# A change to a kernel

A Trainium2 kernel in raw Bass. Each change is traced through the code before it is run; then its result is given, and at the end why.

## The inputs

From the reference program:

~~~python
D_MODEL = 1024
BATCH = 1
SEQ = 128
DEPTH = 2
DEC_BATCH = 1
DEC_SEQ = 128
PAST_LEN = 128
GRID_W = 64
N_EVEN = (DEPTH + 1) // 2
N_ODD = DEPTH // 2
HEADS_A = 4
KEY_A = 128
VAL_A = (D_MODEL // 2) // HEADS_A
HGRN_CHUNK = 16
HEAD_DIM_B = 128
HEADS_B = (D_MODEL // 2) // HEAD_DIM_B
KV_HEADS_B = HEADS_B // 2
Q_BLOCK = 128
ROPE_BASE = 10000.0
HEADS_C = 4
KEY_C = D_MODEL // HEADS_C
VAL_C = 2 * KEY_C
RET_CHUNK = 128
N_GROUPS = 4
EXPERTS_PER_GROUP = 8
N_EXPERTS = N_GROUPS * EXPERTS_PER_GROUP
TOP_K_INNER = 2
D_EXPERT = D_MODEL // 4
EPS = 1e-6
EVEN_SPLITS = (HEADS_A * KEY_A, HEADS_A * VAL_A, HEADS_A * KEY_A, HEADS_A * KEY_A, HEADS_A * VAL_A,
               HEADS_B * HEAD_DIM_B, KV_HEADS_B * HEAD_DIM_B, KV_HEADS_B * HEAD_DIM_B)
EVEN_MIX = HEADS_A * VAL_A + HEADS_B * HEAD_DIM_B
ODD_SPLITS = (HEADS_C * KEY_C, HEADS_C * KEY_C, HEADS_C * VAL_C, HEADS_C * VAL_C)
ODD_MIX = HEADS_C * VAL_C
kernel_name = 'hybrid_flow_backbone_step'
~~~

The reference program's inputs, by name, type and shape:

~~~text
x_prompt: float32 [1, 128, 1024]
x_sample: float32 [1, 128, 1024]
cache_attn_k: float32 [1, 1, 128, 2, 128]
cache_attn_v: float32 [1, 1, 128, 2, 128]
state_hgrn: float32 [1, 1, 2, 4, 128, 128]
state_ret: float32 [1, 1, 2, 4, 256, 512]
c: float32 [1, 1024]
c_ctx: float32 [1024]
mod_w: float32 [2, 1024, 6144]
mod_b: float32 [2, 6144]
norm1_g: float32 [2, 1024]
norm2_g: float32 [2, 1024]
even_w_in: float32 [1, 1024, 3584]
even_w_out: float32 [1, 1024, 1024]
hgrn_lb_logits: float32 [3, 2, 512]
hgrn_norm_g: float32 [1, 4, 128]
attn_qn_g: float32 [1, 128]
attn_kn_g: float32 [1, 128]
odd_w_in: float32 [1, 1024, 6144]
odd_w_out: float32 [1, 2048, 1024]
ret_decay_logit: float32 [1, 2, 4]
ret_gn_g: float32 [1, 4, 512]
moe_w_group: float32 [2, 1024, 4]
moe_b_group: float32 [2, 4]
moe_w_expert: float32 [2, 1024, 32]
moe_b_expert: float32 [2, 32]
moe_w_gate: float32 [2, 32, 1024, 256]
moe_w_up: float32 [2, 32, 1024, 256]
moe_w_down: float32 [2, 32, 256, 1024]
final_norm_g: float32 [1024]
~~~

## The kernel

This version passes the check below. Parts that the changes do not touch are left out, as marked.

~~~python
from contextlib import ExitStack
import concourse.bass as bass
from concourse import mybir
from concourse.alu_op_type import AluOpType as ALU
ACT = mybir.ActivationFunctionType
AX = mybir.AxisListType.X
F32 = mybir.dt.float32
I32 = mybir.dt.int32
SIGMOID, SILU, EXP, LN, SQRT, SQUARE, COPY = (
    ACT.Sigmoid, ACT.Silu, ACT.Exp, ACT.Ln, ACT.Sqrt, ACT.Square, ACT.Copy)
P = 128
S = 2
# ... lines 13 to 70 left out
def backbone(nc, A, O):
    ctx = ExitStack()
    with ctx:
        def sb(name, shape, dt=F32):
            return ctx.enter_context(nc.sbuf_tensor(name, shape, dt))
        def sem(name):
            return ctx.enter_context(nc.semaphore(name))
# ... lines 78 to 163 left out
        LG = small[:, 80:88]
# ... lines 165 to 186 left out
        CNT = sb("CNT", [P, 2], I32)
        rbias = sb("rbias", [1, 2, NG + NE])
        landed = [sem(f"landed{i}") for i in range(RING)]
        used = sem("used")
        params_in = sem("params_in")
        x_in = sem("x_in")
        pad_clear = sem("pad_clear")
        bias_in = sem("bias_in")
        cast_done = sem("cast_done")
        c_sig = sem("c_sig")
        c_ready = sem("c_ready")
        mod_ready = sem("mod_ready")
        lb_t = sem("lb_t")
        lb_ready = sem("lb_ready")
        x_ready = sem("x_ready")
        first_gain_in = sem("first_gain_in")
        gain_in = sem("gain_in")
        gain_used = sem("gain_used")
        sq_ready = sem("sq_ready")
        std_ready = sem("std_ready")
        scale_done = sem("scale_done")
        scale_ready = sem("scale_ready")
        shift_done = sem("shift_done")
        prep_done = sem("prep_done")
# ... lines 211 to 217 stand in the diff
        gate_ready = sem("gate_ready")
        branch_done = sem("branch_done")
        in_free_a = sem("in_free_a")
        in_free_v = sem("in_free_v")
        f_ready = sem("f_ready")
        lf_ready = sem("lf_ready")
        key_ready = sem("key_ready")
        gs_ready = sem("gs_ready")
        half_done = sem("half_done")
        half_read = sem("half_read")
        lft_done = sem("lft_done")
        lft_ready = sem("lft_ready")
        cums_done = sem("cums_done")
        exps_ready = sem("exps_ready")
        qk_ready = sem("qk_ready")
        scores_done = sem("scores_done")
        k2_done = sem("k2_done")
        pt_ready = sem("pt_ready")
        k2_ready = sem("k2_ready")
        kv_done = sem("kv_done")
        states_ready = sem("states_ready")
        group_done = sem("group_done")
        state_out = sem("state_out")
        oa_std = sem("oa_std")
        oa_ready = sem("oa_ready")
        oat_done = sem("oat_done")
        mix_ready = sem("mix_ready")
        b_ss = sem("b_ss")
        b_std = sem("b_std")
        b_ready = sem("b_ready")
        bt_done = sem("bt_done")
        bt_ready = sem("bt_ready")
        bs_done = sem("bs_done")
        b_max = sem("b_max")
        b_exp = sem("b_exp")
        b_prob = sem("b_prob")
        bp_done = sem("bp_done")
        bp_ready = sem("bp_ready")
        bo_done = sem("bo_done")
# ... lines 257 to 263 stand in the diff
        ct_done = sem("ct_done")
        ct_ready = sem("ct_ready")
        cd_ready = sem("cd_ready")
        cs_done = sem("cs_done")
        cp_ready = sem("cp_ready")
        kd_ready = sem("kd_ready")
        co_done = sem("co_done")
        cstate_done = sem("cstate_done")
        sf_ready = sem("sf_ready")
        sf_out = [sem(f"sf_out{i}") for i in range(4)]
        c_std = sem("c_std")
        c_y = sem("c_y")
        c_scaled = sem("c_scaled")
        odd_half_done = sem("odd_half_done")
        odd_half_read = sem("odd_half_read")
        g_ready = sem("g_ready")
        cm_done = sem("cm_done")
        cm_ready = sem("cm_ready")
        gn_in = sem("gn_in")
        rw_in = sem("rw_in")
        logit_sum = sem("logit_sum")
        logit_read = sem("logit_read")
        logit_done = sem("logit_done")
        r_gexp_in = sem("r_gexp_in")
        r_gexp = sem("r_gexp")
# ... lines 289 to 318 left out
        class Steps:
            def __init__(self, eng, s):
                self.eng, self.sem, self.n = eng, s, 0
            def link(self, ins):
                self.mark(ins)
                self.wait()
            def mark(self, ins):
                ins.then_inc(self.sem, 1)
                self.n += 1
            def wait(self):
                self.eng.wait_ge(self.sem, self.n)
# ... lines 330 to 410 left out
        def _(pool):
# ... lines 412 to 423 left out
                pool.dma_start(rbias[:, l, NG:], A["moe_b_expert"][l:l + 1]).then_inc(cast_done, 16)
            pool.dma_start(small[:, 80:88], A["ret_decay_logit"][0].rearrange("a b -> (a b)").partition_broadcast(P))\
                .then_inc(cast_done, 16)
            def next_gain(n, src):
                pool.wait_ge(gain_used, n)
                pool.dma_start(gain[:, :], src.partition_broadcast(P)).then_inc(gain_in, 16)
            pool.wait_ge(h_ready, 2)
            pool.wait_ge(gain_used, 1)
            pool.dma_start(GNA, A["hgrn_norm_g"][0].rearrange("h v -> (h v)").partition_broadcast(P))\
                .then_inc(cast_done, 16)
            for d in range(2):
                pool.dma_start(S0A[:, d, :].rearrange("p (h v) -> p h v", h=HA),
                               A["state_hgrn"][0, 0, d].rearrange("h k v -> k h v")).then_inc(cast_done, 16)
            for d in range(2):
                pool.wait_ge(states_ready, d + 1)
                pool.dma_start(O["new_state_hgrn"][0, 0, d].rearrange("h k v -> k h v"),
                               ST[:, 3, :].rearrange("p (h v) -> p h v", h=HA)).then_inc(state_out, 16)
            pool.wait_ge(gs_ready, 1)
            next_gain(1, A["norm2_g"][0])
            pool.wait_ge(b_ready, 1)
            pool.dma_start(O["new_attn_k"][0, 0].rearrange("t h d -> t (h d)"),
                           QKV[:, 0, 4:6, :].rearrange("p a b -> p (a b)")).then_inc(out_sem, 16)
            pool.dma_start(O["new_attn_v"][0, 0].rearrange("t h d -> t (h d)"),
                           QKV[:, 0, 6:8, :].rearrange("p a b -> p (a b)")).then_inc(out_sem, 16)
            pool.wait_ge(out_sem, 32)
# ... lines 449 to 455 stand in the diff
                pool.wait_ge(sf_ready, n + 1)
                h, d, j = n // 4, (n // 2) % 2, n % 2
                pool.dma_start(O["new_state_ret"][0, 0, d, h, P * j:P * j + P, :], SF[:, n % 4, :])\
                    .then_inc(sf_out[n % 4], 16)
            for n in range(4):
                pool.wait_ge(sf_out[n], 16 * HC)
            next_gain(4, A["final_norm_g"])
            pool.wait_ge(h_ready, 10)
            pool.dma_start(O["y_prompt"][0], normed[:, 0, :]).then_inc(out_sem, 16)
            pool.dma_start(O["y_sample"][0], normed[:, 1, :]).then_inc(out_sem, 16)
            pool.wait_ge(out_sem, 64)
            pool.wait_ge(state_out, 32)
        @block.tensor
        def _(pe):
            def matmul(out, lhsT, rhs, start, stop, **kw):
                return nc.tensor.matmul(out, lhsT, rhs, start=start, stop=stop, skip_group_check=True, **kw)
            def mod_block(l, b, n, bank):
                if n >= 1:
                    pe.wait_ge(mod_ready, n)
                for q in range(2):
                    item = ("mod", l, b, q)
                    arrived(pe, item)
                    w = ring[:, slot(item), :].rearrange("p (k n) -> p k n", k=4)
                    for k in range(4):
                        for half in range(2):
                            g = 2 * (k % 2) + half
                            mm = matmul(PS[32 * g:32 * g + 32, bank, :], cpad[:, 4 * q + k, 2 - 2 * l:34 - 2 * l],
                                        w[:, k, BANK * half:BANK * half + BANK],
                                        start=(q == 0 and k < 2), stop=(q == 1 and k >= 2))
                    mm.then_inc(used, 1)
            def broadcast(bank, l, b):
                for s in range(S):
                    for half in range(2):
                        mm = matmul(PS[:, bank[s] + half, :], selb_c[:, l, s, half, :], modrow[:, b, :], True, True)
                return mm
            def keep_warm(k, bank):
                for _ in range(k):
                    matmul(PS[:, bank, :], ident, const[:, 0:BANK], True, True)
            def shifts(n, l, b):
                for s in range(S):
                    if s:
                        pe.wait_ge(x_ready, 2 * n - 1)
                    for half in range(2):
                        mm = matmul(PS[:, 4 + 2 * s + half, :], selb_c[:, l, s, half, :], modrow[:, b, :], True, True)
                    mm.then_inc(shift_done, 1)
                pe.wait_ge(x_ready, 2 * n)
                keep_warm(2, 1)
            def turn_h(n):
                for s in range(S):
                    pe.wait_ge(h_ready, 2 * n + s + 1)
                    for k in range(KT):
# ... lines 507 to 515 stand in the diff
                    pe.wait_ge(cast_done, 16 * 12)
                for k in range(KT):
                    matmul(PS[0:NG + NE, 4, P * s:P * s + P], RW[:, k, :], HT[:, k, P * s:P * s + P], k == 0, False)
                return matmul(PS[0:NG + NE, 4, P * s:P * s + P], rbias[:, l, :], cst("ones")[0:1, :], False, True)
            pe.wait_ge(params_in, 64)
            nc.tensor.transpose(PS[:, 1, 0:24], lbrow[:, :], ident[0:24, 0:24]).then_inc(lb_t, 1)
            pe.wait_ge(c_ready, 1)
            pe.wait_ge(pad_clear, 3)
            mod_block(0, 1, 0, 6)
            keep_warm(2, 4)
            pe.wait_ge(lb_ready, 1)
            pe.wait_ge(mod_ready, 1)
            broadcast((0, 2), 0, 1).then_inc(scale_done, 1)
            keep_warm(3, 4)
            mod_block(0, 0, 1, 6)
# ... lines 531 to 537 stand in the diff
                mod_block(l, b, 2 + len(MOD_LATE) - len(late) - 1, bank)
            for i, c in enumerate(EVEN_ORDER[:4]):
                item = ("even_in", c)
                bank = 2 * i
                if i == 3:
                    pe.wait_ge(mod_ready, 4)
                arrived(pe, item)
                w = ring[:, slot(item), :].rearrange("p (k n) -> p k n", k=KT)
                if c in (QA, ZF, ZB):
                    for h in range(HA):
                        for k in range(KT):
                            mm = matmul(PS[:, bank + h // 2, 256 * (h % 2):256 * (h % 2) + 256],
                                        w[:, k, P * h:P * h + P], HT[:, k, :], k == 0, k == KT - 1)
                else:
                    for s in range(S):
                        for k in range(KT):
                            mm = matmul(PS[:, bank + s, :], HT[:, k, P * s:P * s + P], w[:, k, :],
                                        k == 0, k == KT - 1)
                mm.then_inc(used, 1)
                if i in MOD_BANK:
                    if i == 3:
                        pe.wait_ge(in_free_a, 2)
                    late_mod(MOD_BANK[i])
            halves = [(c, s) for c in EVEN_ORDER[4:] for s in range(S)]
            def half_chunk():
# ... lines 563 to 689 left out
            def project_out(kind, chunks, src, n):
                l = n // 2
                broadcast((4, 6), l, 2).then_inc(gate_done, 1)
                for q in range(chunks):
                    if q == 1:
                        pe.wait_ge(gate_ready, n + 2)
                        broadcast((4, 6), l, 4).then_inc(scale_done, 1)
                    item = (kind, q)
                    arrived(pe, item)
                    w = ring[:, slot(item), :].rearrange("p (k n) -> p k n", k=4)
                    for k in range(4):
                        kk = 4 * q + k
                        for s in range(S):
                            for half in range(2):
                                mm = matmul(PS[:, 2 * s + half, :], src[:, kk, P * s:P * s + P],
                                            w[:, k, BANK * half:BANK * half + BANK],
                                            kk == 0, kk == 4 * chunks - 1)
                    mm.then_inc(used, 1)
                pe.wait_ge(scale_ready, 4 * l + 4)
                shifts(n + 1, l, 3)
                turn_h(n + 1)
            pe.wait_ge(mix_ready, 4)
            pe.wait_ge(mod_ready, 2 + len(MOD_LATE))
            project_out("even_out", 2, HT, 0)
# ... lines 714 to 720 stand in the diff
                    mm = nc.tensor.transpose(PS[:, 5, 256 + 64 * s:256 + 64 * s + NG + NE], LTS[:, P * s:P * s + P],
                                             ident[0:NG + NE, 0:NG + NE])
                mm.then_inc(logit_done, 1)
                prep = [(l, 5, s) for s in range(S)] + ([(1, 1, s) for s in range(S)] if l == 0 else [])
                def prepare(i):
                    l_, b, s = prep[i]
                    for half in range(2):
                        mm = matmul(PS[:, PREP_BANK[i] + half, :], selb_c[:, l_, s, half, :], modrow[:, b, :],
                                    True, True)
                    mm.then_inc(prep_done, 1)
                def start_zero(a):
                    if a + 1 < len(prep):
                        pe.wait_ge(prep_read, 4 * l + a + 2)
                    for half in range(2):
                        matmul(PS[:, 2 * a + half, :], zero, const[0:1, 0:BANK], True, False)
                for i in range(min(3, len(prep))):
                    prepare(i)
                pe.wait_ge(mask_ready, l + 1)
                matmul(PS[:, 5, 0:NE], cst("upper"), MASK[:, 0, :], True, True)
                matmul(PS[:, 5, 64:64 + NE], cst("ones"), MASK[:, 0, :], True, False)
                matmul(PS[:, 5, 64:64 + NE], cst("upper"), MASK[:, 1, :], False, True)
                matmul(PS[:, 5, 128:128 + NE], cst("ones"), MASK[:, 0, :], True, False)
                matmul(PS[:, 5, 128:128 + NE], cst("ones"), MASK[:, 1, :], False, True).then_inc(prefix_done, 1)
                start_zero(0)
                if len(prep) > 3:
# ... lines 746 to 779 left out
                def pair(p, par, first=False, last=False):
# ... lines 781 to 789 left out
                    pe.wait_ge(landed[sl[0]], p2 + lv[0])
                    gate_or_up(0, sl[0], par).then_inc(used, 1)
                    if first:
                        start_zero(1)
                    else:
                        pe.wait_ge(yg0_ready, t)
                        pe.wait_ge(yg1_ready, t)
                        pe.wait_ge(wselt_ready, t)
                        scatter(1 - par)
                    pe.wait_ge(landed[sl[1]], p2 + lv[1])
                    gate_or_up(1, sl[1], par).then_inc(used, 1)
                    if not last:
                        pe.wait_ge(sel_ready, p * 2 + (34 * l + 4))
                        gather(0, 1 - par).then_inc(gather0_done, 1)
                        pe.wait_ge(wsel_ready, p * 2 + (34 * l + 4))
                        pe.wait_ge(wselt_ready, t + 1)
                        turn_select(1 - par)
                    pe.wait_ge(act_ready, t + 1)
                    turn_act().then_inc(turn_done, 1)
                    if not last:
                        gather(1, 1 - par).then_inc(gather1_done, 1)
                        pe.wait_ge(xg0_ready, t + 2)
                    pe.wait_ge(actt_ready, t + 1)
                    pe.wait_ge(landed[sl[2]], p2 + lv[2])
                    down(0, sl[2]).then_inc(down0_done, 1)
# ... lines 815 to 824 stand in the diff
                with pe.Fori(0, NPAIR // 2 - 1) as i:
                    pair(i * 2 + 1, 1)
                    pair(i * 2 + 2, 0)
                pair(NPAIR - 1, 1, last=True)
                pe.wait_ge(yg0_ready, 16 * l + NPAIR)
                pe.wait_ge(yg1_ready, 16 * l + NPAIR)
                pe.wait_ge(wselt_ready, 16 * l + NPAIR)
                scatter(1)
                pe.wait_ge(count_ready, l + 1)
                most = pe.value_load(CNT[0:1, 0:1], min_val=0, max_val=S * P)
                with pe.If(most > CAP):
                    matmul(PS[:, 0, :], zero, const[0:1, 0:BANK], False, False).then_inc(ov["used"], 1)
                    matmul(PS[:, 1, :], zero, const[0:1, 0:BANK], False, False).then_inc(ov["scat"], 1)
                    with pe.Fori(0, ROUNDS - 1) as r:
                        with pe.Fori(0, NPAIR) as p:
                            t = r * NPAIR + p
                            pe.wait_ge(ov["sel"], t * 4 + 4)
                            pe.wait_ge(ov["yg"], t * 2 + 1)
                            gather(0, 0)
                            gather(1, 0)
                            turn_select(0).then_inc(ov["gath"], 1)
                            pe.wait_ge(ov["xg"], t * 3 + 3)
                            pe.wait_ge(ov["in0"], t * 16 + 16)
                            gate_or_up(0, 0, 0).then_inc(ov["used"], 1)
                            pe.wait_ge(ov["in1"], t * 16 + 16)
                            gate_or_up(1, 1, 0).then_inc(ov["used"], 1)
                            pe.wait_ge(ov["act"], t + 1)
                            turn_act().then_inc(ov["turn"], 1)
                            pe.wait_ge(ov["actt"], t + 1)
                            pe.wait_ge(ov["in2"], t * 16 + 16)
                            down(0, 2)
                            down(1, 2).then_inc(ov["used"], 1)
                            pe.wait_ge(ov["yg"], t * 2 + 3)
                            scatter(0).then_inc(ov["scat"], 1)
                matmul(PS[:, 3, :], zero, const[0:1, 0:BANK], False, True).then_inc(branch_done, 1)
# ... lines 860 to 866 stand in the diff
                if i >= 4:
                    pe.wait_ge(c_free_a, i - 3)
                    pe.wait_ge(c_free_v, i - 3)
                arrived(pe, item)
                w = ring[:, slot(item), :].rearrange("p (k n) -> p k n", k=KT)
                for s in range(S):
                    for k in range(KT):
                        mm = matmul(PS[:, bank + s, :], HT[:, k, P * s:P * s + P], w[:, k, :], k == 0, k == KT - 1)
                mm.then_inc(used, consumed)
            for c in range(5):
                odd_chunk(c, c)
            pe.wait_ge(c_free_a, 5)
            pe.wait_ge(c_free_v, 5)
            pe.wait_ge(c_dm, HC)
            pe.wait_ge(c_scaled, 1)
            def odd_half(c, s):
                n = ODD_HALVES.index((c, s))
                if n:
                    pe.wait_ge(odd_half_read, n)
                arrived(pe, ("odd_in", c))
                w = ring[:, slot(("odd_in", c)), :].rearrange("p (k n) -> p k n", k=KT)
                for k in range(KT):
                    mm = matmul(PS[:, 3, :], HT[:, k, P * s:P * s + P], w[:, k, :], k == 0, k == KT - 1)
                if s:
                    mm.then_inc(used, 3 if c == 11 else 1)
# ... lines 892 to 939 left out
                        pe.wait_ge(cm_ready, u - 1)
                    for j in range(4):
                        mm = nc.tensor.transpose(PS[:, u % 2, P * j:P * j + P],
                                                 VY[:, s, BANK * q + P * j:BANK * q + P * j + P], ident)
                    mm.then_inc(cm_done, 1)
            pe.wait_ge(cm_ready, 8)
            pe.wait_ge(c_y, 2 * HC)
            pe.wait_ge(odd_half_read, len(ODD_HALVES))
            pe.wait_ge(sf_ready, 16)
            project_out("odd_out", 4, MIXC, 2)
            moe(1)
        @block.scalar
        def _(act):
            st = Steps(act, a_step)
            A_ = nc.scalar.activation
            def norm(n):
                for s in range(S):
                    if n:
                        act.wait_ge(x_ready, 2 * n + s - 1)
                    else:
                        act.wait_ge(x_in, 32)
                    A_(squares[:, s, :], X[:, s, :], SQUARE, accum_out=sumsq[:, s:s + 1]).then_inc(sq_ready, 1)
                    act.wait_ge(sq_ready, 2 * n + s + 1)
                    A_(sumsq[:, s:s + 1], sumsq[:, s:s + 1], SQRT, scale=1.0 / D, bias=EPS_COL).then_inc(std_ready, 1)
            def evac_ht(n):
# ... lines 965 to 971 stand in the diff
                    A_(GATE[:, s, :], PS[:, 4 + 2 * s:6 + 2 * s, :].rearrange("p b n -> p (b n)"), COPY)\
                        .then_inc(gate_ready, 1)
            EPS_COL = small[:, 150:151]
            act.wait_ge(params_in, 64)
            act.wait_ge(pad_clear, 3)
            A_(csig, cvec[:, :, :], SIGMOID).then_inc(c_sig, 1)
            act.wait_ge(c_ready, 2)
            A_(lbtmp[:, :, :], lbtmp[:, :, :], EXP).then_inc(c_sig, 1)
            norm(0)
            act.wait_ge(params_in, 80)
            evac_ht(0)
            for i, c in enumerate(EVEN_ORDER[:4]):
                bank = 2 * i
                byhead = PS[:, bank:bank + 2, :].rearrange("p b n -> p (b n)").rearrange("p (h t) -> p h t", h=HA)
                act.wait_ge(used, AT[("even_in", c)] + 1)
                if c in (ZF, ZB):
                    d = 0 if c == ZF else 1
                    A_(LF[:, d, :, :], byhead, SIGMOID).then_inc(f_ready, 1)
                    A_(KEYT[:, d, :, :], byhead, SIGMOID, scale=-1.0).then_inc(in_free_a, 1)
                elif c == QA:
                    A_(SG[:, :, :], byhead, SIGMOID).then_inc(f_ready, 1)
                    for d in range(2):
                        act.wait_ge(key_ready, 2 * d + 1)
                        A_(LF[:, d, :, :], LF[:, d, :, :], LN).then_inc(lf_ready, 1)
                else:
# ... lines 997 to 1067 left out
            def moe(l):
                ov = OV[l]
                def prep(i, dst):
                    act.wait_ge(prep_done, 4 * l + i + 1)
                    A_(dst, PS[:, PREP_BANK[i]:PREP_BANK[i] + 2, :].rearrange("p b n -> p (b n)"), COPY).then_inc(prep_read, 1)
                act.wait_ge(r_gexp_in, l + 1)
                A_(G4[:, 1, :], G4[:, 1, :], EXP).then_inc(r_gexp, 1)
                prep(0, GATE[:, 0, :])
                prep(1, GATE[:, 1, :])
                act.wait_ge(r_exp_in, l + 1)
                A_(s1[:, 8:10], s1[:, 8:10], EXP).then_inc(r_exp, 1)
                if l == 0:
                    prep(2, GAIN[:, 0, :])
                    prep(3, GAIN[:, 1, :])
# ... lines 1082 to 1110 left out
                    A_(small[:, 152:153], EPS_COL, COPY).then_inc(ov["yg"], 1)
                    with act.Fori(0, ROUNDS - 1) as r:
                        with act.Fori(0, NPAIR) as p:
                            t = r * NPAIR + p
                            act.wait_ge(ov["gath"], t + 1)
                            xg_half(0, 0).then_inc(ov["xg"], 1)
                            xg_half(1, 0).then_inc(ov["xg"], 1)
                            wselt(0).then_inc(ov["xg"], 1)
                            act.wait_ge(ov["used"], t * 3 + 3)
                            A_(SILB, PS[:, 6, 0:FE], SILU).then_inc(ov["sil"], 1)
                            act.wait_ge(ov["turn"], t + 1)
                            A_(ACTT[:, :, :].rearrange("p j t -> p (j t)"), PS[:, 7, 0:256], COPY)\
                                .then_inc(ov["actt"], 1)
                            act.wait_ge(ov["used"], t * 3 + 4)
                            A_(YG[:, 0, :], PS[:, 4, :], COPY).then_inc(ov["yg"], 1)
                            A_(YG[:, 1, :], PS[:, 5, :], COPY).then_inc(ov["yg"], 1)
            norm(1)
            evac_ht(1)
            moe(0)
            norm(2)
            evac_ht(2)
            def evac_odd(c):
                bank = 2 * (c % 4)
                act.wait_ge(used, AT[("odd_in", c)] + 1)
                dst = QKc[:, 0, 512 * c:512 * c + 512] if c < 4 else VY[:, 0, 512 * (c - 4):512 * (c - 4) + 512]
# ... lines 1136 to 1145 stand in the diff
                    st.mark(A_(KDC[:, j:j + 1], powers_c[:, 2 + d:3 + d], EXP, scale=LG[:, j:j + 1]))
            for h in range(HC):
                if h:
                    act.wait_ge(c_dm, h)
                A_(LGP[:, 0, :], cst("relp"), EXP, scale=LG[:, h:h + 1]).then_inc(c_pow, 1)
                A_(LGP[:, 1, :], cst("relm"), EXP, scale=LG[:, HC + h:HC + h + 1]).then_inc(c_pow, 1)
            for c in range(2, 5):
                evac_odd(c)
            def read_half(c, s):
                n = ODD_HALVES.index((c, s))
                if s:
                    act.wait_ge(used, AT[("odd_in", c)] + 1)
                else:
                    act.wait_ge(odd_half_done, c - 4)
                if c < 8:
                    A_(VY[:, 0, VC * (c - 4):VC * (c - 3)], PS[:, 3, :], COPY).then_inc(odd_half_read, 1)
                else:
                    g = n - 6
                    if g:
                        act.wait_ge(g_ready, g)
                    A_(GB, PS[:, 3, :], SILU).then_inc(odd_half_read, 1)
            act.wait_ge(c_dm, HC)
            for s in range(S):
                for h in range(HC):
                    u = HC * s + h
# ... lines 1171 to 1174 left out
                    if s:
                        if h:
                            act.wait_ge(cd_ready, h)
                        A_(LGP[:, 0, :], cst("rowf"), EXP, scale=LG[:, h:h + 1]).then_inc(c_pow, 1)
                        A_(LGP[:, 1, :], cst("rowb"), EXP, scale=LG[:, HC + h:HC + h + 1]).then_inc(c_pow, 1)
# ... lines 1180 to 1208 left out
        def _(dve):
# ... lines 1210 to 1225 left out
                        .then_inc(scale_ready, 1)
                dve.wait_ge(scale_ready, 2 * n + 2)
                V.tensor_copy(small[:, 151:152], small[:, 150:151]).then_inc(gain_used, 1)
            def normalize(n, s, gains):
                dve.wait_ge(std_ready, 2 * n + s + 1)
                st.link(V.reciprocal(rstd[:, s:s + 1], sumsq[:, s:s + 1]))
                ins = V.scalar_tensor_tensor(out=normed[:, s, :], in0=X[:, s, :], scalar=rstd[:, s:s + 1], in1=gains,
                                             op0=ALU.mult, op1=ALU.mult)
                if n == 4:
                    ins.then_inc(h_ready, 1)
                else:
                    st.link(ins)
            def shift(n, s):
                dve.wait_ge(shift_done, 2 * n + s if n else 1)
                V.tensor_tensor(H[:, s, :, :].rearrange("t k p -> t p k"),
                                normed[:, s, :].rearrange("t (p k) -> t p k", k=KT),
                                PS[:, 4 + 2 * s:6 + 2 * s, :].rearrange("t b n -> t (b n)")
                                .rearrange("t (p k) -> t p k", k=KT), ALU.add).then_inc(h_ready, 1)
            def norm(n):
                dve.wait_ge(scale_ready, 2 * n + 2)
                for s in range(S):
                    normalize(n, s, GAIN[:, s, :])
                    shift(n, s)
            def evac_ht(n):
# ... lines 1250 to 1256 stand in the diff
                    dve.wait_ge(prep_read, 2 if n == 1 else 6)
                else:
                    dve.wait_ge(used, AT[("even_out", 1) if n == 0 else ("odd_out", 3)] + 1)
                    dve.wait_ge(gate_ready, n + 2)
                for s in range(S):
                    st.link(V.tensor_tensor(GATE[:, s, :], PS[:, 2 * s:2 * s + 2, :].rearrange("p b n -> p (b n)"),
                                            GATE[:, s, :], ALU.mult))
                    V.tensor_tensor(X[:, s, :], X[:, s, :], GATE[:, s, :], ALU.add).then_inc(x_ready, 1)
            V.memset(modrow[:, :, :].bitcast(mybir.dt.uint32), 0).then_inc(pad_clear, 1)
            V.memset(cpad[:, :, :], 0.0).then_inc(pad_clear, 1)
            V.memset(small[:, 150:151], EPS).then_inc(pad_clear, 1)
            dve.wait_ge(c_sig, 1)
            dve.wait_ge(pad_clear, 3)
            V.tensor_tensor(cpad[:, :, 2:2 + S], cvec[:, :, :].rearrange("p s k -> p k s"), csig.rearrange("p s k -> p k s"), ALU.mult).then_inc(c_ready, 1)
            dve.wait_ge(lb_t, 1)
            st.link(V.tensor_copy(lbcol[:, :, :].rearrange("p a b -> p (a b)"), PS[:, 1, 0:24]))
            st.link(V.tensor_tensor(lb[:, 0, :], lbcol[:, 0, :], lbcol[:, 1, :], ALU.max))
            st.link(V.tensor_tensor(lb[:, 0, :], lb[:, 0, :], lbcol[:, 2, :], ALU.max))
            for a in range(3):
                ins = V.tensor_tensor(lbtmp[:, a, :], lbcol[:, a, :], lb[:, 0, :], ALU.subtract)
                if a < 2:
                    st.mark(ins)
            st.wait()
            ins.then_inc(c_ready, 1)
# ... lines 1281 to 1300 left out
            for i, c in enumerate(EVEN_ORDER[:4]):
# ... lines 1302 to 1305 left out
                if c in (ZF, ZB):
                    d = 0 if c == ZF else 1
                    dve.wait_ge(f_ready, d + 1)
                    for h in range(HA):
# ... lines 1310 to 1312 left out
                        if h < HA - 1:
                            st.mark(ins)
                    ins.then_inc(key_ready, 1)
                    dve.wait_ge(in_free_a, i + 1)
                    for h in range(HA):
                        j = HA * d + h
                        ins = V.tensor_scalar(KEYT[:, d, h, :], KEYT[:, d, h, :], lb[:, 1, j:j + 1], None, ALU.mult)
                        if h < HA - 1:
                            st.mark(ins)
                    ins.then_inc(key_ready, 1)
                    st.wait()
# ... lines 1324 to 1336 left out
            def norm_qk(s):
                qk = QKV[:, s, 0:6, :]
                st.link(V.tensor_tensor(qk, qk, bcast(rsB[:, 6 * s:6 * s + 6].unsqueeze(2), [P, 6, P]), ALU.mult))
                st.mark(V.tensor_tensor(QKV[:, s, 0:4, :], QKV[:, s, 0:4, :],
# ... lines 1341 to 1343 left out
            def rope_qk(a, n):
# ... lines 1345 to 1347 left out
                st.mark(V.tensor_tensor(t[0], x1, c_, ALU.mult))
                st.mark(V.tensor_tensor(t[1], x2, s_, ALU.mult))
                st.mark(V.tensor_tensor(t[2], x2, c_, ALU.mult))
                st.link(V.tensor_tensor(t[3], x1, s_, ALU.mult))
                st.mark(V.tensor_tensor(x1, t[0], t[1], ALU.subtract))
                st.link(V.tensor_tensor(x2, t[2], t[3], ALU.add))
            def hgrn_out(s):
                dve.wait_ge(oa_std, s + 1)
                st.link(V.reciprocal(rsA[:, HA * s:HA * s + HA], ssA[:, HA * s:HA * s + HA]))
                for h in range(HA):
                    j = HA * s + h
                    gsv = GS[:, s, P * h:P * h + P]
                    ins = V.scalar_tensor_tensor(out=gsv, in0=PS[:, 6 + s, P * h:P * h + P], scalar=rsA[:, j:j + 1],
                                                 in1=gsv, op0=ALU.mult, op1=ALU.mult)
                    if h < HA - 1:
                        st.mark(ins)
                st.wait()
# ... lines 1365 to 1453 left out
            def moe(l):
# ... lines 1455 to 1465 left out
                st.mark(V.tensor_tensor(g4[0], lg4, gm, ALU.is_equal))
                V.tensor_tensor(g4[1], lg4, gm, ALU.subtract).then_inc(r_gexp_in, 1)
                st.wait()
# ... lines 1469 to 1473 left out
                st.mark(V.reciprocal(prob, gsum))
                lge = LGT[:, :, NG:].rearrange("p s (g e) -> p s g e", g=NG)
                for s in range(S):
                    st.mark(V.tensor_tensor(PRD[:, NG * s:NG * s + NG, :], lge[:, s, :, :],
                                            bcast(g4[0][:, s, :].unsqueeze(2), [P, NG, EG]), ALU.mult))
                st.wait()
                e8 = [E8[:, i, :].rearrange("p (s e) -> p s e", s=S) for i in range(8)]
                for s in range(S):
                    st.mark(V.tensor_reduce(e8[0][:, s, :], PRD[:, NG * s:NG * s + NG, :].rearrange("p g e -> p e g"),
                                            AX, ALU.add))
                st.wait()
                tie = bcast(cst("tie8").unsqueeze(1), [P, S, EG])
                def top(logits, m, hot):
                    st.link(V.tensor_reduce(m, logits, AX, ALU.max))
                    st.link(V.tensor_tensor(hot, logits, bcast(m.unsqueeze(2), [P, S, EG]), ALU.is_equal))
# ... lines 1489 to 1498 left out
                for s in range(S):
                    st.mark(V.tensor_tensor(MASK[:, s, :].rearrange("p (g e) -> p g e", g=NG),
                                            bcast(g4[0][:, s, :].unsqueeze(2), [P, NG, EG]),
                                            bcast(e8[6][:, s, :].unsqueeze(1), [P, NG, EG]), ALU.mult))
                st.wait()
# ... lines 1504 to 1510 left out
                st.mark(V.tensor_tensor(e8[4], e8[1], bcast(w1.unsqueeze(2), [P, S, EG]), ALU.mult))
                st.mark(V.tensor_tensor(e8[5], e8[3], bcast(w2.unsqueeze(2), [P, S, EG]), ALU.mult))
                st.wait()
                st.link(V.tensor_tensor(e8[4], e8[4], e8[5], ALU.add))
                st.mark(V.memset(CW[:, :, NE:], 0.0))
                st.mark(V.memset(POS[:, :, NE:], -1.0))
                for s in range(S):
                    gh = bcast(g4[0][:, s, :].unsqueeze(2), [P, NG, EG])
                    st.mark(V.tensor_tensor(CW[:, s, 0:NE].rearrange("p (g e) -> p g e", g=NG), gh,
                                            bcast(e8[4][:, s, :].unsqueeze(1), [P, NG, EG]), ALU.mult))
                st.wait()
# ... lines 1522 to 1529 left out
                def build(p, par, sel_sig, wsel_sig):
                    for s in range(S):
                        ins = V.tensor_tensor(
# ... lines 1533 to 1567 left out
                if l == 0:
                    dve.wait_ge(prep_read, 4)
# ... lines 1570 to 1607 left out
            def rope(part):
                x1, x2 = xq[:, 4 * part:4 * part + 4, 0:P], xq[:, 4 * part:4 * part + 4, P:2 * P]
                st.mark(V.tensor_tensor(tmp[:, 0, :, :], x1, c_, ALU.mult))
                st.mark(V.tensor_tensor(tmp[:, 1, :, :], x2, s_, ALU.mult))
                st.mark(V.tensor_tensor(tmp[:, 2, :, :], x2, c_, ALU.mult))
                st.link(V.tensor_tensor(tmp[:, 3, :, :], x1, s_, ALU.mult))
                st.mark(V.tensor_tensor(x1, tmp[:, 0, :, :], tmp[:, 1, :, :], ALU.subtract))
# ... lines 1615 to 1617 left out
            for h in range(HC):
                dve.wait_ge(c_pow, 2 * h + 2)
                st.mark(V.tensor_tensor(LGP[:, 0, :], LGP[:, 0, :], cst("ge"), ALU.mult))
# ... lines 1621 to 1642 left out
            dve.wait_ge(a_step, ACT_STEPS_KD)
            for s in range(S):
                for h in range(HC):
# ... lines 1646 to 1656 left out
                    if s:
                        dve.wait_ge(c_pow, 2 * HC + 2 * (h + 1))
                        for d in range(2):
                            ins = V.tensor_tensor(QD[:, 2 * d:2 * d + 2, :], TT[:, 0:2, :],
# ... lines 1661 to 1664 left out
                        c = HEAD_HALVES[u][1][0]
                        dve.wait_ge(used, AT[("odd_in", c)] + 1)
                        V.tensor_copy(VY[:, 1, VC * (c - 4):VC * (c - 3)], PS[:, 3, :]).then_inc(odd_half_read, 1)
                    elif u < 5:
                        gate(2 * u - 6)
                        gate(2 * u - 5)
                    else:
                        gate(u - 1)
                    dve.wait_ge(co_done, u + 1)
                    st.link(V.bn_stats(bnC[:, s, h, :], PS[:, 2, :]))
                    V.bn_aggr(mvC[:, u, :], bnC[:, s, h, :]).then_inc(c_std, 1)
                    dve.wait_ge(c_std, 2 * u + 2)
                    st.link(V.reciprocal(rsC[:, u:u + 1], sdC[:, u:u + 1]))
                    yv = VY[:, s, VC * h:VC * h + VC]
                    V.tensor_scalar(yv, PS[:, 2, :], mvC[:, u, 0:1], rsC[:, u:u + 1],
                                    ALU.subtract, ALU.mult).then_inc(c_y, 1)
                    dve.wait_ge(c_y, u + 1)
                    st.link(V.tensor_tensor(yv, yv, GNC[:, VC * h:VC * h + VC], ALU.mult))
            gate(7)
            dve.wait_ge(cm_done, 8)
            scaled_gain(3, (4, 6))
            residual(2)
            norm(3)
            evac_ht(3)
            moe(1)
# ... lines 1690 to 1696 stand in the diff
        a, b = CONST_AT[name]
        c[:, a:b] = np.asarray(v, np.float32).reshape(P, b - a)
    t = np.arange(P)
    a, b = t[:, None], t[None, :]
    same = (a // SUB) == (b // SUB)
    put("ident", a == b)
    mid_f, mid_b = (b // SUB) * SUB + SUB // 2 - 1, (b // SUB) * SUB + SUB // 2
    fwd = [1.0 * (same & (a <= b)) - 1.0 * (same & (a <= mid_f)), 1.0 * (same & (a <= b)), 1.0 * (same & (a > b))]
    bwd = [1.0 * (same & (a >= b)) - 1.0 * (same & (a >= mid_b)), 1.0 * (same & (a >= b)), 1.0 * (same & (a < b))]
    put("cums", np.concatenate(fwd + bwd, 1))
    put("relp", np.maximum(b - a, 0))
    put("relm", np.maximum(a - b, 0))
    put("ge", b >= a)
    put("le", b <= a)
    put("powers", np.stack([t + 1, P - t, P - 1 - t, t], 1))
    put("rowf", np.broadcast_to(t + 1, (P, P)))
    put("rowb", np.broadcast_to(P - t, (P, P)))
    row, col = (t // 64).astype(np.float32), (t % 64).astype(np.float32)
    for width, cn, sn in ((128, "cosb", "sinb"), (256, "cosc", "sinc")):
        nf = width // 4
        inv = (10000.0 ** (-np.arange(nf, dtype=np.float64) / nf)).astype(np.float32)
        ang = np.concatenate([row[:, None] * inv, col[:, None] * inv], 1)
        put(cn, np.cos(ang.astype(np.float64)))
        put(sn, np.sin(ang.astype(np.float64)))
    put("upper", a < b)
# ... lines 1722 to 1741 left out
def kernel(**inputs):
# ... lines 1743 to 1747 left out
    for name in _INS:
        a = np.ascontiguousarray(inputs[name])
        arrays[f"in_{name}"] = a
        ins[name] = nc.dram_tensor(f"in_{name}", a.shape, F32, kind="ExternalInput").ap()
    arrays["in_consts"] = shape_constants(np)
    ins["consts"] = nc.dram_tensor("in_consts", (P, NCONST), F32, kind="ExternalInput").ap()
# ... lines 1754 to 1758 left out
~~~

## The check

Each version is built for the chip and then run in the instruction-level simulator with its race detector on. The run must end, and the outputs must be finite and agree with the reference within bounds. A version can fail by a data race, a semaphore race, a deadlock, NaN or inf, wrong values, a read of memory that it has not written, or a refusal by the build. The simulator fills memory that was never written with NaN and refuses most reads of bytes that still belong to an earlier tile.

## Change 1, to the kernel above

~~~diff
--- before.py
+++ after.py
@@ -211,7 +211,8 @@
         prep_read = sem("prep_read")
         h_ready = sem("h_ready")
         ht_done = sem("ht_done")
-        ht_ready = sem("ht_ready")
+        ht_ready_a = sem("ht_ready_a")
+        ht_ready_v = sem("ht_ready_v")
         v_step = sem("v_step")
         a_step = sem("a_step")
         gate_done = sem("gate_done")
@@ -257,7 +258,6 @@
         out_sem = sem("out_sem")
         c_free_a = sem("c_free_a")
         c_free_v = sem("c_free_v")
-        c_lg = sem("c_lg")
         c_dm = sem("c_dm")
         c_rope = sem("c_rope")
         c_pow = sem("c_pow")
@@ -449,7 +449,8 @@
             next_gain(2, A["norm1_g"][1])
             pool.wait_ge(logit_done, 1)
             router_weights(1)
-            pool.wait_ge(ht_ready, 12)
+            pool.wait_ge(ht_ready_a, 6)
+            pool.wait_ge(ht_ready_v, 6)
             pool.dma_start(GNC, A["ret_gn_g"][0].rearrange("h v -> (h v)").partition_broadcast(P)).then_inc(gn_in, 16)
             next_gain(3, A["norm2_g"][1])
             for n in range(2 * HC * 2):
@@ -507,9 +508,6 @@
                         mm = nc.tensor.transpose(PS[:, 2 * s + k // 4, P * (k % 4):P * (k % 4) + P],
                                                  H[:, s, k, :], ident)
                     mm.then_inc(ht_done, 1)
-                    if s == 0 and n % 2:
-                        pe.wait_ge(ht_ready, 4 * n + 2)
-                        logits(n // 2, 0)
             def logits(l, s):
                 if s == 0:
                     pe.wait_ge(rw_in, 32 * (l + 1))
@@ -531,7 +529,8 @@
             pe.wait_ge(mod_ready, 2)
             broadcast((4, 6), 0, 0).then_inc(shift_done, 1)
             turn_h(0)
-            pe.wait_ge(ht_ready, 4)
+            pe.wait_ge(ht_ready_a, 2)
+            pe.wait_ge(ht_ready_v, 2)
             late = list(MOD_LATE)
             def late_mod(bank):
                 l, b = late.pop(0)
@@ -714,7 +713,11 @@
             def moe(l):
                 base = AT[("moe", l, 0, 0)]
                 ov = OV[l]
-                pe.wait_ge(ht_ready, 4 * (2 * l + 2))
+                pe.wait_ge(ht_ready_a, 4 * l + 3)
+                pe.wait_ge(ht_ready_v, 4 * l + 3)
+                logits(l, 0)
+                pe.wait_ge(ht_ready_a, 4 * l + 4)
+                pe.wait_ge(ht_ready_v, 4 * l + 4)
                 logits(l, 1).then_inc(logit_sum, 1)
                 pe.wait_ge(logit_read, l + 1)
                 for s in range(S):
@@ -815,10 +818,10 @@
                     if not last:
                         pe.wait_ge(xg1_ready, t + 2)
                     down(1, sl[2]).then_inc(used, 1)
-                pe.wait_ge(prep_read, 4 * l + len(prep))
                 pe.wait_ge(sel_ready, 34 * l + 2)
                 gather(0, 0).then_inc(gather0_done, 1)
                 gather(1, 0).then_inc(gather1_done, 1)
+                pe.wait_ge(prep_read, 4 * l + len(prep))
                 pe.wait_ge(wsel_ready, 34 * l + 2)
                 turn_select(0).then_inc(turn_done, 1)
                 pair(0, 0, first=True)
@@ -860,7 +863,8 @@
             moe(0)
             shifts(2, 1, 0)
             turn_h(2)
-            pe.wait_ge(ht_ready, 12)
+            pe.wait_ge(ht_ready_a, 6)
+            pe.wait_ge(ht_ready_v, 6)
             def odd_chunk(c, i, consumed=1):
                 item = ("odd_in", c)
                 bank = 2 * (i % 4)
@@ -965,7 +969,7 @@
                 for s in range(S):
                     act.wait_ge(ht_done, 2 * n + s + 1)
                     A_(HT[:, 0:4, P * s:P * s + P], PS[:, 2 * s, :].rearrange("p (k t) -> p k t", k=4), COPY)\
-                        .then_inc(ht_ready, 1)
+                        .then_inc(ht_ready_a, 1)
             def gates(n):
                 act.wait_ge(gate_done, n // 2 + 1)
                 for s in range(S):
@@ -1136,10 +1140,10 @@
                 A_(dst, PS[:, bank, :], COPY).then_inc(c_free_a, 1)
             act.wait_ge(cast_done, 16 * 12)
             st.link(A_(LG, LG, SIGMOID))
-            A_(LG, LG, LN).then_inc(c_lg, 1)
+            st.mark(A_(LG, LG, LN))
             evac_odd(0)
             evac_odd(1)
-            act.wait_ge(c_lg, 1)
+            st.wait()
             for d in range(2):
                 for h in range(HC):
                     j = HC * d + h
@@ -1250,7 +1254,7 @@
                 for s in range(S):
                     dve.wait_ge(ht_done, 2 * n + s + 1)
                     V.tensor_copy(HT[:, 4:8, P * s:P * s + P], PS[:, 2 * s + 1, :].rearrange("p (k t) -> p k t", k=4))\
-                        .then_inc(ht_ready, 1)
+                        .then_inc(ht_ready_v, 1)
             def residual(n):
                 if n % 2:
                     dve.wait_ge(branch_done, n // 2 + 1)
@@ -1690,7 +1694,7 @@
             gain_now(4)
             for s in range(S):
                 normalize(4, s, gain[:, :])
-ACT_STEPS_KD = 1 + 8 + 8
+ACT_STEPS_KD = 2 + 8 + 8
 def shape_constants(np):
     c = np.zeros((P, NCONST), np.float32)
     def put(name, v):
~~~

### Trace

1. The diff in order.
 - `ht_ready` becomes `ht_ready_a` and `ht_ready_v`; `c_lg` goes.
 - Pool's wait of 12 becomes 6 and 6.
 - `turn_h` loses the early `logits(n // 2, 0)` with its wait.
 - The wait after `turn_h(0)` becomes 2 and 2.
 - `moe(l)` waits 4l+3 on each, runs `logits(l, 0)`, waits 4l+4 on each, runs `logits(l, 1)`.
 - `prep_read` is waited after the first two gathers, not before.
 - The wait after `turn_h(2)` becomes 6 and 6.
 - The two `evac_ht` functions increment their own semaphore.
 - LN on `LG` is marked on `a_step`; `st.wait()` replaces the `c_lg` wait.
 - `ACT_STEPS_KD` goes from 17 to 18.

2. Counts of the split semaphores. Each `evac_ht(n)` runs `for s in range(S)` once on its engine, so ACT adds 2 to `ht_ready_a` per n and DVE adds 2 to `ht_ready_v`. After n=0 both hold 2; after n=1, 4; after n=2, 6; after n=3, 8. The waits are 2 (n=0), 6 (n=2), 3 and 4 for l=0 (n=1), 7 and 8 for l=1 (n=3). Every value is reached, and 4l+3 names exactly the s=0 half of n=2l+1. Each semaphore has one incrementing engine, whose queue the Trainium skill's PSUM page calls strict FIFO, so no other increment can stand in.

3. Does the moved `logits(l, 0)` read written HT? It reads `HT[:, k, 0:128]` for k 0..7. ACT writes k 0..3 and DVE k 4..7, both now waited at 4l+3. The waits on `rw_in` and `cast_done` sit inside `logits` under `s == 0`, so they move with the call. Tile s=1 is guarded by 4l+4. Both halves are ordered.

4. Bank use of the moved call. It writes bank 4, columns 0..127, rows 0..35. The transposes in `turn_h` write banks `2 * s + k // 4`, that is 0 to 3, so the evacuations still running for s=1 are in banks 2 and 3. Bank 4 was last read by DVE's `shift(n, 0)`, which increments `h_ready`; PE waited for `2 * n + 1` and then `2 * n + 2`. `logits(l, 0)` finishes its group before `logits(l, 1)` opens its own in that bank, so the second start clears bits of a closed group only. `logit_sum` sits on the last matmul of s=1, and matmuls complete in program order, so it also covers s=0.

5. Could the later position form a cycle? In the old code PE waited between the s=0 and s=1 transposes; now it issues s=1 after `h_ready` 2n+2. DVE makes that in `norm(n)` before its `evac_ht(n)`, and needs `shift_done` from `shifts`, issued earlier on PE. Neither depends on the logits. Pool's `router_weights(1)` follows `logit_done` 1, from `moe(0)`, and `rw_in` 64 is needed only in `moe(1)`. Pool's wait for 6 and 6 needs n=2, which follows `moe(0)` on every engine. No cycle appears.

6. HT reuse. `evac_ht(2)` rewrites HT only after `ht_done` 5, which PE issues after all of `moe(0)`, the moved logits included. For n=1 the `even_out` matmuls that read HT precede the transposes whose `ht_done` releases the overwrite. That ordering stands.

7. The moved `prep_read` wait: do gathers touch a prep bank that ACT still reads? `PREP_BANK` and the body of `gather` are left out. The printed lines fix much. `start_zero(0)` writes banks 0, 1 after `prep_read` 4l+2, and `start_zero(1)` banks 2, 3 after 4l+3, which matches preps 1 and 2 there. In `pair`, `xg0_ready` is waited before `down(0)` and `xg1_ready` before `down(1)`; the overflow code reads the downs from banks 4 and 5. Those waits make sense if gather(0) and gather(1) share banks 4 and 5 with the downs.

8. Prep 0 is issued while bank 5 holds the transposed logits, beside preps in 0..3, which leaves 6 and 7. Prep 3 is issued after `start_zero(0)`, when 0 and 1 hold accumulators, 2 and 3 prep 2, and bank 5 the prefix sums; 6 and 7 are free by `prep_read` 2. Bank 7 takes `turn_act` and bank 6 the gate and up results, so `turn_select` and `pair(0, 0)` are the probable writers needing the full `prep_read`, and the wait still stands ahead of both. For l=1, `len(prep)` is 2, and `start_zero(0)` has already waited for 6, so the move changes nothing. The exact value of `PREP_BANK[3]` is the one unseen point; were it 4, the gathers would collide with ACT.

9. Gathers against other readers of banks 4 and 5. Logits in bank 4 were released by `logit_read`. Prefix sums in bank 5 feed the positions from which the selection is built, so `sel_ready` 34l+2, still waited before the gathers, follows them. The later `prep_read` wait cannot hang: `prepare(3)` is issued earlier on PE and ACT's `prep(3)` stands before its gather work.

10. `LG` on ACT. The SIGMOID link adds 1 to `a_step`, LN now adds another, and the evacuations add none. `st.wait()` waits for the count including LN before the first EXP reads `LG[:, j:j + 1]`, so the read-after-write stays covered by a completion semaphore. The 8 KDC marks follow. The total through KDC rises by one, whatever earlier marks the left-out lines hold; `ACT_STEPS_KD` rises from 17 to 18, so DVE's wait still ends at the same KDC mark. At 17 it would have missed the last one; the constant was moved with it. All increments come from ACT in order.

11. Leftover names. No printed line outside the diff uses `ht_ready` or `c_lg`; the omitted lines are stated to be untouched. The semaphore total is one more and one less. No buffer grows.

12. Weighing. Nothing printed fails. The riskiest new access is the pair of gathers ahead of the `prep_read` wait; the bank sharing implied by `xg0_ready`, `xg1_ready` and the downs puts them in 4 and 5, while prep 3 fits only 6 and 7, and the wait kept before `turn_select` closes those. The forecast is a pass, with a PSUM race as the alternative should prep 3 sit in bank 4.

Verdict before the run: it passes the check (chance of passing: 87 in 100).

### Result

The version passed the check.

## Why change 1 passed

A near version failed with a semaphore race:

~~~text
SemaphoreRace: DVE (I-3858) increments semaphore 130:ht_ready from 6 to 7 and is not ordered after PE (I-1327)'s wait for it >= 6, which can be met by Activation (I-3052) (incremented it to 5) and also by this update: on hardware the wait may pass after either.
~~~

From that version to this one (the hunks that bear on the fault; 6 others are left out):

~~~diff
--- before.py
+++ after.py
@@ -212,5 +212,6 @@
         h_ready = sem("h_ready")
         ht_done = sem("ht_done")
-        ht_ready = sem("ht_ready")
+        ht_ready_a = sem("ht_ready_a")
+        ht_ready_v = sem("ht_ready_v")
         v_step = sem("v_step")
         a_step = sem("a_step")
@@ -712,7 +714,9 @@
                 base = AT[("moe", l, 0, 0)]
                 ov = OV[l]
-                pe.wait_ge(ht_ready, 8 * l + 6)
+                pe.wait_ge(ht_ready_a, 4 * l + 3)
+                pe.wait_ge(ht_ready_v, 4 * l + 3)
                 logits(l, 0)
-                pe.wait_ge(ht_ready, 8 * l + 8)
+                pe.wait_ge(ht_ready_a, 4 * l + 4)
+                pe.wait_ge(ht_ready_v, 4 * l + 4)
                 logits(l, 1).then_inc(logit_sum, 1)
                 pe.wait_ge(logit_read, l + 1)
@@ -965,5 +970,5 @@
                     act.wait_ge(ht_done, 2 * n + s + 1)
                     A_(HT[:, 0:4, P * s:P * s + P], PS[:, 2 * s, :].rearrange("p (k t) -> p k t", k=4), COPY)\
-                        .then_inc(ht_ready, 1)
+                        .then_inc(ht_ready_a, 1)
             def gates(n):
                 act.wait_ge(gate_done, n // 2 + 1)
@@ -1250,5 +1255,5 @@
                     dve.wait_ge(ht_done, 2 * n + s + 1)
                     V.tensor_copy(HT[:, 4:8, P * s:P * s + P], PS[:, 2 * s + 1, :].rearrange("p (k t) -> p k t", k=4))\
-                        .then_inc(ht_ready, 1)
+                        .then_inc(ht_ready_v, 1)
             def residual(n):
                 if n % 2:
~~~

The delicate place is `logits(l, 0)`, now issued after both sets of transposes. PE must know that both s=0 copies into HT have landed: ACT's k 0..3 and DVE's k 4..7.

The near version waited there with `pe.wait_ge(ht_ready, 8 * l + 6)` on one counter that both `evac_ht` functions raised. For l=0 it stands at 4 after n=0. ACT's copies for s=0 and s=1 alone could bring it to 6 while DVE's s=0 copy is outstanding. The message says that the wait for >= 6 can be met by Activation's increment to 5 and also by DVE's own update from 6 to 7. The instructions are likely those `evac_ht` copies, which hold every printed increment of `ht_ready`; the message gives engines, instruction numbers and counts, not source lines. The deciding rule is the checker's: an increment that the wait did not count, and that can meet the wait in place of one that it counted, is a race when it is ordered neither after the wait nor after the increments that the wait counted.

In the kernel before the change the shared counter was safe: PE waited `4 * n + 2` before issuing the s=1 transposes, so no s=1 copy could count early. Moving the logits removed that order. `ht_ready_a` and `ht_ready_v`, each waited at `4 * l + 3`, replace it: each has one incrementing engine, and the PSUM page of the Trainium skill calls the ScalarE and VectorE queues strict FIFO. How the near version behaves on a chip is not run.

The trace in hindsight. The forecast was right. Step 2 decided it: one incrementing engine per semaphore, with waits 3 and 4 for l=0 and 7 and 8 for l=1. It did not say that the removed wait between the transposes was what had made a shared counter safe, though step 5 mentions that wait.

One detail is too wide: step 7 gives `start_zero(1)` a wait of 4l+3, but `if a + 1 < len(prep)` makes that wait for l=0 only, since `len(prep)` is 2 for l=1. Step 12 gave its main weight to the gathers, whereas the near version shows the danger lay at the logits wait. Steps 7 and 8 rested on the left-out `gather` and `PREP_BANK`, and step 10 partly on left-out earlier marks. The pass settles, for the simulator, that the moved `prep_read` wait and `ACT_STEPS_KD` of 18 raise no fault.

To carry over. When a wait between two rounds of work is removed, recount every semaphore that two engines raise: if one engine's later increment can fill in for the other's earlier one, a threshold between the rounds no longer proves both are done.
